# A change to a kernel

A Trainium2 kernel in Tile for eight cores. Each change is traced through the code before it is run; then its result is given, and at the end why.

## The inputs

From the reference program:

~~~python
D_MODEL = 1024
BATCH = 1
SEQ = 1024
DEPTH = 1
N_HEADS = 8
HEAD_DIM = 64
N_KV_HEADS = 2
GROUP = N_HEADS // N_KV_HEADS
ATTN_WIDTH = N_HEADS * HEAD_DIM
KV_WIDTH = 2 * N_KV_HEADS * HEAD_DIM
N_NSA_BRANCHES = 3
CMP_BLOCK = 32
CMP_STRIDE = 16
CMP_HIDDEN = 64
SEL_BLOCK = 64
SEL_TOP_N = 16
WINDOW = 512
Q_BLOCK = 128
POOL_GROUPS = 4
POOL_GROUP_DIM = 128
POOL_WIDTH = POOL_GROUPS * POOL_GROUP_DIM
POOL_WINDOWS = (2, 4, 8, 16)
N_MIXERS = 2
D_FF = 4 * D_MODEL
IN_WIDTH = ATTN_WIDTH + N_NSA_BRANCHES * KV_WIDTH + N_NSA_BRANCHES * N_HEADS + POOL_WIDTH + N_MIXERS * D_MODEL
EPS = 1e-6
NEG = -1e30
FORCE = 1e6
kernel_name = "nsa_pool_gated_hybrid"
_drawn_inputs = setup_float32
def setup_float32(seed: int = 0) -> dict:
    key = jax.random.key(0)
    ks = jax.random.split(key, 16)
    def nrm(k, shape, fan_in):
        return jax.random.normal(k, shape, jnp.float32) * (fan_in ** -0.5)
    def gain(k, shape):
        return 1.0 + 0.02 * jax.random.normal(k, shape, jnp.float32)
    return {
        "x": jax.random.normal(ks[0], (BATCH, SEQ, D_MODEL), jnp.float32),
        "norm1_g": gain(ks[1], (DEPTH, D_MODEL)),
        "w_in": nrm(ks[2], (DEPTH, D_MODEL, IN_WIDTH), D_MODEL),
        "cmp_pe": 0.02 * jax.random.normal(ks[3], (DEPTH, 2, CMP_BLOCK, HEAD_DIM), jnp.float32),
        "cmp_w1": nrm(ks[4], (DEPTH, 2, CMP_BLOCK, HEAD_DIM, CMP_HIDDEN), CMP_BLOCK * HEAD_DIM),
        "cmp_w2": nrm(ks[5], (DEPTH, 2, CMP_HIDDEN, HEAD_DIM), CMP_HIDDEN),
        "w_attn_proj": nrm(ks[6], (DEPTH, ATTN_WIDTH, D_MODEL), ATTN_WIDTH),
        "w_pool": nrm(ks[7], (DEPTH, POOL_GROUPS, POOL_GROUP_DIM, POOL_GROUP_DIM), POOL_GROUP_DIM),
        "pool_scale": gain(ks[8], (DEPTH, POOL_WIDTH)),
        "w_pool_proj": nrm(ks[9], (DEPTH, POOL_WIDTH, D_MODEL), POOL_WIDTH),
        "w_out": nrm(ks[10], (DEPTH, D_MODEL, D_MODEL), D_MODEL),
        "norm2_g": gain(ks[11], (DEPTH, D_MODEL)),
        "w_ff1": nrm(ks[12], (DEPTH, D_MODEL, D_FF), D_MODEL),
        "w_ff2": nrm(ks[13], (DEPTH, D_FF, D_MODEL), D_FF),
        "final_g": gain(ks[14], (D_MODEL,)),
    }
def setup_float32(seed=0):
    import zlib
    import numpy as np
    out = dict(_drawn_inputs(seed))
    spreads = {}
    factors = {'norm1_g': 4.742,
     'cmp_pe': 200.0,
     'pool_scale': 18.338,
     'norm2_g': 13.312,
     'final_g': 23.653}
    for name, (base, spread) in spreads.items():
        noise = np.random.default_rng([zlib.crc32(name.encode()), seed]).standard_normal(out[name].shape)
        drawn = base * np.exp(spread * noise) if base else spread * noise
        out[name] = __import__('jax').numpy.asarray(drawn.astype(out[name].dtype))
    for name, factor in factors.items():
        out[name] = (out[name] * factor).astype(out[name].dtype)
    return out
def setup_inputs():
    return {k: jnp.asarray(v).astype(jnp.bfloat16) for k, v in setup_float32(0).items()}
~~~

## The kernel

This version passes the check below. Parts that the changes do not touch are left out, as marked.

~~~python
from concourse import mybir
import concourse.bass as bass
from concourse.kernels.custom_comms.operand import DstId, remote_transfer
from concourse.libnrt import (
    TRN2_NUM_CORES_PER_NODE as NODE,
    PhysicalAddress,
    get_dma_mask_from_physical,
    logical_to_physical_core_id,
)
BF = mybir.dt.bfloat16
F32 = mybir.dt.float32
ALU = mybir.AluOpType
ACT = mybir.ActivationFunctionType
AX = mybir.AxisListType
ALL = [list(range(8))]
NEGM = -1e30
def input_shard_spec():
    return {"x": (None, ("core_a", "core_b", "hbm"), None)}
def kernel(tc, ins, outs):
    nc = tc.nc
    x_d = ins["x"][0]
    w_in_d = ins["w_in"][0].rearrange("(ko p) c -> p ko c", p=128)
    out_d = outs[0][0]
    from contextlib import ExitStack
    with ExitStack() as es:
        sb = es.enter_context(tc.sbuf_pool(name="sb", bufs=1))
        wp = es.enter_context(tc.sbuf_pool(name="wp", bufs=5))
# ... lines 28 to 30 left out
        pf = es.enter_context(tc.psum_pool(name="pf", bufs=1))
        e1s = es.enter_context(ExitStack())
        e1 = e1s.enter_context(tc.sbuf_pool(name="e1", bufs=1))
        def big():
            return pb.tile([128, 1024], F32, name="big")
        def mm1(dt=F32):
            if dt == BF:
                return pm.tile([128, 1024], BF, name="mm1")
            return pm.tile([128, 512], F32, name="mm1")
        def one(pool, name, dt=F32):
            return pool.tile([128, 1024 if dt == BF else 512], dt, name=name)
        chain = []
        gate = []
        def sync_dep(inst, on, why):
            tc.add_manual_dep(inst.ins, on.ins.name,
                              mybir.DependencyInfo(mybir.DependencyClass.Sync, mybir.DependencyReason.DATA),
                              reason=why)
        def load(out, in_, depth=4):
            i = nc.sync.dma_start(out=out, in_=in_)
            if len(chain) >= depth:
                sync_dep(i, chain[-depth], "load pacing")
            if gate:
                sync_dep(i, gate.pop(), "exchange first")
            chain.append(i)
            return i
# ... lines 56 to 59 left out
        zeros = sb.tile([128, 512], BF, name="zeros")
        nc.vector.memset(zeros[:], 0.0)
        warm = sb.tile([128, 1], F32, name="warm")
        nc.scalar.activation(warm[:], zeros[:, 0:1], ACT.Tanh)
        x_sb = sb.tile([128, 1024], BF, name="x_sb")
        nc.sync.dma_start(out=x_sb[:], in_=x_d)
        gv = sb.tile([20, 128], BF, name="gv")
        nc.sync.dma_start(out=gv[0:8, :], in_=ins["norm1_g"][0].rearrange("(a b) -> a b", b=128))
        wa = e1.tile([128, 8, 1408], BF, name="wa")
# ... lines 69 to 72 left out
        pe_sb = sb.tile([32, 2, 64], BF, name="pe_sb")
        nc.sync.dma_start(out=pe_sb[:], in_=ins["cmp_pe"][0].rearrange("b l d -> l b d"))
        grow = sb.tile([1, 1024], BF, name="grow")
        nc.sync.dma_start(out=grow[:], in_=ins["final_g"][:].unsqueeze(0))
        wpi = sb.tile([128, 8, 408], BF, name="wpi")
        load(wpi[:, 0:2, :], w_in_d[:, 0:2, 1408:1816], depth=9)
        w1 = sb.tile([128, 32, 64], BF, name="w1")
        w2 = sb.tile([128, 64], BF, name="w2")
        w1v = ins["cmp_w1"][0].rearrange("b l d h -> b d l h")
        def keep_warm(n):
            t = one(pf, "fill")
            for _ in range(n):
                nc.tensor.matmul(t[:, 0:512], lhsT=zeros[:, 0:128], rhs=zeros[:], start=True, stop=True)
        keep_warm(4)
        ident = sb.tile([128, 128], BF, name="ident")
        ones = sb.tile([128, 128], BF, name="ones")
        mhalf = sb.tile([128, 1], F32, name="mhalf")
        ii = e1.tile([128, 8, 2], F32, name="ii")
        aug = e1.tile([128, 3, 8, 64], BF, name="aug")
        QKt = sb.tile([128, 8, 400], BF, name="QKt")
        QK = QKt[:, :, 0:384].rearrange("p r (a b) -> p r a b", a=3)
        KC = sb.tile([128, 64], BF, name="KC")
        Tsend = e1.tile([64, 8, 400], BF, name="Tsend")
        Ts = Tsend[:, :, 0:384].rearrange("p r (a b) -> p r a b", a=3)
        Csend = e1.tile([128, 8, 128], BF, name="Csend")
        Nsend = e1.tile([128, 8, 134], BF, name="Nsend")
        C = sb.tile([128, 8, 128], BF, name="C")
        N = sb.tile([128, 8, 134], BF, name="N")
# ... lines 101 to 122 left out
        def aug_T(k):
            t = one(po, "ops", BF) if k == 2 else mm1(BF)
            tv = t[:].rearrange("p (a b) -> p a b", a=8)
            for j in range(8):
                nc.tensor.transpose(tv[64:128, j, :], aug[:, k, j, :], ident[:])
            augT.append(tv)
        aug_T(0)
        aug_T(1)
        gT = sb.tile([128, 20], F32, name="gT")
        sq = e1.tile([128, 1024], BF, name="sq_junk")
        ss = e1.tile([128, 2], F32, name="ss_n1")
# ... lines 134 to 136 left out
        rs1 = e1.tile([128, 1], F32, name="rs_n1")
# ... lines 138 to 141 left out
        xs = e1.tile([128, 1024], BF, name="xs_n1")
        nc.vector.tensor_scalar(xs[:], x_sb[:], rs1[:], None, op0=ALU.mult)
        hT = sb.tile([128, 8, 128], BF, name="hT_n1")
        tg = one(po, "ops", BF)
        nc.tensor.transpose(tg[:, 0:8], gv[0:8, :], ident[0:8, 0:8])
        ta = pb.tile([128, 2048], BF, name="big")[:, 0:640].rearrange("p (a b) -> p a b", a=5)
# ... lines 148 to 157 left out
        tri = sb.tile([128, 128], BF, name="tri")
        nc.gpsimd.affine_select(out=tri[:], in_=zeros[:, 0:128], pattern=[[-1, 128]], compare_op=ALU.is_ge,
                                fill=NEGM, base=0, channel_multiplier=1)
        edg = sb.tile([128, 128], BF, name="edg")
        nc.gpsimd.affine_select(out=edg[:], in_=zeros[:, 0:128], pattern=[[1, 128]], compare_op=ALU.is_gt,
                                fill=NEGM, base=0, channel_multiplier=-1)
        dsel = sb.tile([128, 8], BF, name="dsel")
        nc.gpsimd.memset(dsel[:], 0.0)
        for b in range(2):
            nc.gpsimd.affine_select(out=dsel[96:112, :], in_=dsel[96:112, :], pattern=[[-1, 8]],
                                    compare_op=ALU.not_equal, fill=1.0, base=-8 * b, channel_multiplier=1)
        nc.gpsimd.affine_select(out=KC[64:128, :], in_=ones[64:128, 0:64], pattern=[[-1, 64]], compare_op=ALU.is_equal,
                                fill=0.0, base=-1, channel_multiplier=1)
        nc.gpsimd.iota(KC[64:65, :], pattern=[[16, 64]], base=32, channel_multiplier=0,
                       allow_small_or_imprecise_dtypes=True)
        nc.gpsimd.memset(KC[64:65, 63:64], NEGM)
        QC = sb.tile([128, 1024], BF, name="QC")
        for b in range(2):
            nc.gpsimd.affine_select(out=QC[64:128, b * 512:(b + 1) * 512], in_=zeros[64:128, :], pattern=[[1, 512]],
                                    compare_op=ALU.is_ge, fill=NEGM, base=512 * b - 15, channel_multiplier=-16)
        nc.gpsimd.memset(QC[64:65, :], 1.0)
        VC = sb.tile([128, 65], BF, name="VC")
        nc.gpsimd.memset(VC[:, 64:65], 1.0)
        mx = [sb.tile([128, 2, 8], F32, name=f"mx{i}") for i in range(4)]
        for i in range(4):
            nc.gpsimd.memset(mx[i][:], 0.0)
        def proj_T(t, n, cols):
            for k in range(8):
                nc.tensor.matmul(t[:, n * 128:(n + 1) * 128], lhsT=cols(k), rhs=hT[:, k, :],
                                 start=(k == 0), stop=(k == 7))
            return t[:, n * 128:(n + 1) * 128]
        def put(g, out, in_):
            return (nc.scalar.copy if g else nc.vector.tensor_copy)(out, in_)
        def cols(c):
            return lambda k: wa[:, k, c:c + 128]
        gth = e1.tile([128, 24], F32, name="gth")
        def proj_V(br):
            t = one(po, "ops") if br else one(pf, "fill")
            c, n = ((896, 128), (1152, 152))[br]
            for k in range(8):
                nc.tensor.matmul(t[:, 0:n], lhsT=hT[:, k, :], rhs=wa[:, k, c:c + n], start=(k == 0), stop=(k == 7))
            if br:
                nc.scalar.activation(gth[:], t[:, 128:152], ACT.Tanh, scale=0.5)
            for g in range(2):
                put(br and not g, Nsend[:, 4 * g:4 * g + 4, br * 65:br * 65 + 64],
                    t[:, g * 64:(g + 1) * 64].unsqueeze(1).to_broadcast([128, 4, 64]))
        Kc = e1.tile([64, 2, 2, 128], BF, name="Kc")
# ... lines 205 to 211 left out
        for a in range(2):
            t = big()
            for n in range(2):
                c = a * 256 + n * 128
                proj_T(t, n, cols(c))
            tv = t[:, 0:256].rearrange("p (a b) -> p a b", a=2)
            for z in range(2):
                dst = Ts[:, 4 * a + z:4 * a + 4:2, 0, :]
                if z:
                    lastT = nc.scalar.activation(dst, tv[z * 64:z * 64 + 64], ACT.Copy, scale=0.125)
                else:
                    nc.vector.tensor_scalar(dst, tv[z * 64:z * 64 + 64], 0.125, None, op0=ALU.mult)
        proj_V(0)
        Cc = e1.tile([128, 2, 128], BF, name="Cc")
# ... lines 226 to 232 left out
        u = sb.tile([128, 512], BF, name="u")
        tu = one(pf, "fill")
        for k in range(8):
            nc.tensor.matmul(tu[:, 0:104], lhsT=hT[:, k, :], rhs=wa[:, k, 1304:1408], start=(k == 0), stop=(k == 7))
        nc.scalar.copy(u[:, 0:104], tu[:, 0:104])
        keep_warm(4)
        lastN = nc.vector.tensor_scalar(Nsend[:, :, 130:133], gth[:].rearrange("p (h b) -> p h b", b=3), 0.5, 0.5,
                                        op0=ALU.mult, op1=ALU.add)
        with tc.collective(replica_groups=ALL, shared_outs=[QKt[0:64], C[:], N[:]], sems=3) as cc:
            pat = "R p S f -> S p R f"
            cc.remote_dma_broadcast_einops(QKt[0:64], Tsend[:], remote_sem=cc.sems[2], rearrange=pat)
            cc.remote_dma_broadcast_einops(C[:], Csend[:], remote_sem=cc.sems[0], rearrange=pat)
            cc.remote_dma_broadcast_einops(N[:], Nsend[:], remote_sem=cc.sems[1], rearrange=pat)
            cc.wait_inc(cc.sems[2], 16, acquire=[QKt[0:64]])
            cc.wait_inc(cc.sems[0], 16, acquire=[C[:]])
            cc.wait_inc(cc.sems[1], 16, acquire=[N[:]])
        gate.append(lastC)
        load(wpi[:, 2:5, :], w_in_d[:, 2:5, 1408:1816], depth=9)
        load(wpi[:, 5:8, :], w_in_d[:, 5:8, 1408:1816], depth=9)
        gate.append(lastN)
        for b in range(2):
            load(w1[b * 64:b * 64 + 64, :, :], w1v[b], depth=9)
        load(w2[:], ins["cmp_w2"][0].rearrange("b h e -> (b h) e"), depth=9)
        uall = sb.tile([128, 8, 64], BF, name="uall")
        us = sb.tile([128, 8, 64], BF, name="us")
        uh = sb.tile([128, 64], BF, name="uh")
        def u_proj():
            t = one(pf, "fill")
            for k in range(8):
                nc.tensor.matmul(t[:, 0:408], lhsT=hT[:, k, :], rhs=wpi[:, k, :], start=(k == 0), stop=(k == 7))
                if k % 2:
                    yield
            nc.scalar.copy(u[:, 104:512], t[:, 0:408])
            yield
            t = one(pf, "fill")
            for g in range(4):
                nc.tensor.matmul(t[:, g * 16:(g + 1) * 16], lhsT=u[:, g * 128:(g + 1) * 128], rhs=bhs[:, g, :],
                                 start=True, stop=True)
            nc.scalar.copy(uh[:], t[:, 0:64])
            with tc.collective(replica_groups=ALL, shared_outs=[uall[:]], sems=1) as cc:
                cc.remote_dma_broadcast_einops(uall[:], uh[:], remote_sem=cc.sems[0], repeat="R p f -> S p R f")
                cc.wait_inc(cc.sems[0], 16, acquire=[uall[:]])
        WIN = (2, 4, 8, 16)
        rec = sb.tile([128, 16], F32, name="rec")
        for c in range(16):
            nc.gpsimd.memset(rec[:, c:c + 1], 1.0 / (c + 1))
        bhs = sb.tile([128, 4, 16], BF, name="bhs")
        nc.gpsimd.memset(bhs[:], 0.0)
        for g, w in enumerate(WIN):
            nc.gpsimd.memset(bhs[96:128, g, :], 1.0 / w)
            nc.gpsimd.affine_select(out=bhs[96:128, g, :], in_=bhs[96:128, g, :], pattern=[[-1, 16]],
                                    compare_op=ALU.is_ge, fill=0.0, base=w - 1 - 32, channel_multiplier=1)
        bms = sb.tile([128, 4, 128], BF, name="bms")
        for g, w in enumerate(WIN):
            nc.gpsimd.memset(bms[:, g, :], 1.0 / w)
            nc.gpsimd.affine_select(out=bms[:, g, :], in_=bms[:, g, :], pattern=[[-1, 128]],
                                    compare_op=ALU.is_ge, fill=0.0, base=w - 1, channel_multiplier=1)
        nc.gpsimd.affine_select(out=bms[:], in_=bms[:], pattern=[[0, 4], [1, 128]], compare_op=ALU.is_ge, fill=0.0,
                                base=0, channel_multiplier=-1)
        two = sb.tile([128, 128], BF, name="two")
        nc.gpsimd.tensor_scalar(two[:], ident[:], 2.0, None, op0=ALU.mult)
        rat = sb.tile([128, 4, 16], F32, name="rat")
        nc.gpsimd.memset(rat[:], 0.0)
        self_ = sb.tile([128, 9], F32, name="self_")
        def select():
            for b in range(2):
                nc.vector.tensor_copy(self_[b * 64:b * 64 + 64, :], QKt[0:64, 0, 385:394])
            for g, w in enumerate(WIN):
                nc.vector.tensor_scalar(rat[:, g, 0:w], rec[:, 0:w], float(w), -1.0, op0=ALU.mult, op1=ALU.add)
            nc.vector.tensor_scalar(rat[:], rat[:], self_[:, 8:9], 1.0, op0=ALU.mult, op1=ALU.add)
            nc.vector.tensor_tensor(bms[:, :, 0:16], bms[:, :, 0:16], rat[:], op=ALU.mult)
            nc.vector.tensor_tensor(bms[:], bms[:], ident[:].unsqueeze(1).to_broadcast([128, 4, 128]),
                                    op=ALU.subtract)
        def halo_sel():
            nc.vector.tensor_tensor(us[:], uall[:], self_[:, 0:8].unsqueeze(2).to_broadcast([128, 8, 64]), op=ALU.mult)
        wpl = sb.tile([128, 4, 128], BF, name="wpl")
        wpp = sb.tile([128, 4, 1024], BF, name="wpp")
        wap = sb.tile([128, 4, 1024], BF, name="wap")
        wmg = []
        for m in (1, 0):
            w = wp.tile([128, 8, 1024], BF, name="wbig")
            for q in range(8):
                c = 1816 + m * 1024 + (q // 2) * 256
                k = q % 2 * 4
                load(w[:, k:k + 4, (q // 2) * 256:(q // 2 + 1) * 256], w_in_d[:, k:k + 4, c:c + 256])
            wmg.append(w)
            if m:
                load(wpl[:], ins["w_pool"][0].rearrange("g c d -> c g d"))
                for q in range(4):
                    load(wpp[:, q:q + 1, :],
                         ins["w_pool_proj"][0].rearrange("(g c) d -> c g d", c=128)[:, q:q + 1, :])
        for q in range(4):
            load(wap[:, q:q + 1, :], ins["w_attn_proj"][0].rearrange("(g c) d -> c g d", c=128)[:, q:q + 1, :])
        def load_big(src_fn, name="wbig"):
            w = wp.tile([128, 8, 1024], BF, name=name)
            for q in range(8):
                load(w[:, q:q + 1, :], src_fn(q))
            return w
        wo = load_big(lambda q: ins["w_out"][0].rearrange("(ko p) c -> p ko c", p=128)[:, q:q + 1, :])
        f1v = ins["w_ff1"][0].rearrange("(ko p) c -> p ko c", p=128)
        f2v = ins["w_ff2"][0].rearrange("(j p) c -> p j c", p=128)
        wf1 = [load_big(lambda q, m=m: f1v[:, q:q + 1, m * 1024:(m + 1) * 1024]) for m in range(4)]
        wf2 = [wp.tile([128, 8, 1024], BF, name="wbig") for _ in range(4)]
        PC = ((0, 512), (512, 768), (768, 1024))
        for c0, c1 in PC:
            n = 1024 // (c1 - c0)
            for m in range(4):
                for q in range(8 // n):
                    load(wf2[m][:, q * n:(q + 1) * n, c0:c1], f2v[:, m * 8 + q * n:m * 8 + (q + 1) * n, c0:c1])
        e1s.close()
        e2s = es.enter_context(ExitStack())
        e2 = e2s.enter_context(tc.sbuf_pool(name="e2", bufs=1, reuse_waits="tile"))
        Cf = C[:].rearrange("p r t -> p (r t)")
        hg = e2.tile([128, 64], BF, name="hg")
        nc.vector.memset(hg[:, 63:64], 0.0)
        peb = sb.tile([128, 1], F32, name="peb")
        def compress():
# ... lines 350 to 354 left out
            nc.scalar.copy(peb[:], t[:, 64:65])
            yield
            t = mm1()
            for l in range(32):
# ... lines 359 to 362 left out
            hx = e2.tile([128, 64], F32, name="hx")
            nc.scalar.activation(hx[:, 0:63], t[:, 0:63], ACT.Identity, bias=peb[:])
            yield
            h2_ = e2.tile([128, 64], F32, name="h2_")
            nc.vector.tensor_tensor(h2_[:, 0:63], hx[:, 0:63], hx[:, 0:63], op=ALU.mult)
            nc.vector.tensor_scalar(h2_[:, 0:63], h2_[:, 0:63], 0.044715, 1.0, op0=ALU.mult, op1=ALU.add)
            nc.vector.tensor_tensor(h2_[:, 0:63], h2_[:, 0:63], hx[:, 0:63], op=ALU.mult)
            yield
            nc.scalar.activation(h2_[:, 0:63], h2_[:, 0:63], ACT.Tanh, scale=0.7978845608028654)
            yield
            nc.vector.scalar_tensor_tensor(hg[:, 0:63], h2_[:, 0:63], 1.0, hx[:, 0:63], op0=ALU.add, op1=ALU.mult)
            yield
            t = mm1()
            nc.tensor.matmul(t[0:64, 0:64], lhsT=w2[0:64, :], rhs=hg[0:64, :], start=True, stop=True)
            t2 = mm1()
            for z in range(2):
                nc.tensor.matmul(t2[z * 64:z * 64 + 64, 64:128], lhsT=hg[64:128, :], rhs=w2[64:128, :], start=True,
                                 stop=True)
            nc.scalar.activation(KC[0:64, :], t[0:64, 0:64], ACT.Copy, scale=0.5)
            nc.scalar.activation(VC[:, 0:64], t2[:, 64:128], ACT.Copy, scale=0.5)
            yield
        slope = sb.tile([128, 1], F32, name="slope")
        nc.vector.tensor_copy(slope[64:68, :], QKt[0:4, 0, 384:385])
        nc.vector.tensor_scalar(QK[64:68, :, 0, :], QK[64:68, :, 0, :], slope[64:68, :], None, op0=ALU.mult)
        KR = 128
        def q_cmp():
            nc.vector.tensor_copy(QC[0:64, :].rearrange("p (a b) -> p a b", a=8), QK[0:64, :, 0, :])
            nc.vector.tensor_scalar(QC[64:65, :], QC[64:65, :], slope[64:65, :], None, op0=ALU.mult)
        o_all = sb.tile([128, 8, 64], BF, name="o_all")
        ocw = e2.tile([128, 8, 64], F32, name="ocw")
        def cmp_attn():
            S = big()
# ... lines 395 to 398 left out
            mc = e2.tile([128, 8], F32, name="mc")
            nc.vector.tensor_reduce(mc[:], Sv, axis=AX.X, op=ALU.max)
            nc.vector.tensor_scalar(mc[:], mc[:], -1e20, None, op0=ALU.max)
            sc = e2.tile([128, 8, 64], F32, name="sc")
            nc.vector.tensor_tensor(sc[:], Sv, mc[:].unsqueeze(2).to_broadcast([128, 8, 64]), op=ALU.subtract)
            yield
            Pc = e2.tile([128, 512], BF, name="Pc")
            nc.scalar.activation(Pc[:], sc[:].rearrange("p a b -> p (a b)"), ACT.Exp)
            yield
            t = mm1(BF)
            for a in range(4):
                nc.tensor.transpose(t[:, a * 128:(a + 1) * 128], Pc[:, a * 128:(a + 1) * 128], ident[:])
            PcT = e2.tile([128, 4, 128], BF, name="PcT")
# ... lines 412 to 418 left out
            rc = e2.tile([128, 8], F32, name="rc")
# ... lines 420 to 426 left out
        def max_pass(hf):
            for jj in range(2):
                i = hf * 2 + jj
                if i < 4:
                    S = big()
                    n = i + 1
                    for br in range(2):
                        o = br * 512
                        nc.tensor.matmul(S[:, o:o + n * 128], lhsT=QK[0:KR, i, 0, :], rhs=QK[0:KR, 0:n, 1 + br, :],
                                         start=True, stop=False)
                        nc.tensor.matmul(S[:, o + i * 128:o + n * 128], lhsT=ident[:], rhs=tri[:], start=False, stop=True)
                    nc.vector.tensor_reduce(mx[hf][:, :, i], S[:].rearrange("p (b f) -> p b f", b=2)[:, :, 0:n * 128],
                                            axis=AX.X, op=ALU.max)
                    if jj:
                        nm = sb.tile([128, 16], BF, name=f"nm{hf}")
                        nc.vector.tensor_scalar(nm[:], mx[hf][:].rearrange("p a b -> p (a b)"), -1e20, -1.0,
                                                op0=ALU.max, op1=ALU.mult)
                    yield
                    continue
                for br in range(2):
                    k0 = 0 if br == 0 else max(0, i - 4)
                    S = big()
                    n = i + 1 - k0
                    for c0 in range(0, n, 4):
                        cn = min(4, n - c0)
                        last = c0 + cn == n
                        edge = br == 1 and c0 == 0 and i >= 4
                        nc.tensor.matmul(S[:, c0 * 128:(c0 + cn) * 128], lhsT=QK[0:KR, i, 0, :],
                                         rhs=QK[0:KR, k0 + c0:k0 + c0 + cn, 1 + br, :], start=True,
                                         stop=not (last or edge))
                        if last:
                            nc.tensor.matmul(S[:, (n - 1) * 128:n * 128], lhsT=ident[:], rhs=tri[:], start=False,
                                             stop=not edge)
                        if edge:
                            nc.tensor.matmul(S[:, 0:128], lhsT=ident[:], rhs=edg[:], start=False, stop=True)
                    nc.vector.tensor_reduce(mx[hf][:, br, i:i + 1], S[:, 0:n * 128], axis=AX.X, op=ALU.max)
                    if jj and br:
                        nm = sb.tile([128, 16], BF, name=f"nm{hf}")
                        nc.vector.tensor_scalar(nm[:], mx[hf][:].rearrange("p a b -> p (a b)"), -1e20, -1.0,
                                                op0=ALU.max, op1=ALU.mult)
                    yield
            t = mm1(BF)
            nc.tensor.transpose(t[96:112, 0:128], nm[:], ident[:], tile_position=(0, 96))
            nc.vector.tensor_tensor(
                QK[96:112, hf * 2:hf * 2 + 2, 0, :],
                t[96:112, 0:128].unsqueeze(1).to_broadcast([16, 2, 128]),
                dsel[96:112, hf * 2:hf * 2 + 2].unsqueeze(2).to_broadcast([16, 2, 128]), op=ALU.mult)
            yield
        wsum = []
        last_pv = [None]
        def exp_pass(hf):
            q_lo = hf * 2
            got = []
            for br in range(2):
                segs = []
                for kt in range(0, q_lo + 2):
                    a = max(kt, q_lo)
                    b = q_lo + 1 if br == 0 else min(q_lo + 1, kt + 4)
                    if a <= b:
                        segs.append((kt, a, b + 1))
                banks = []
                for s in sorted(segs, key=lambda s: s[1] - s[2]):
                    for bk in banks:
                        if sum(z[2] - z[1] for z in bk) + s[2] - s[1] <= 4:
                            bk.append(s)
                            break
                    else:
                        banks.append([s])
                P = e2.tile([128, len(banks) * 512], BF, name=f"P{hf}{br}")
                where = {}
                for b0, bk in enumerate(banks):
                    S = mm1()
# ... lines 499 to 515 left out
                    nc.scalar.activation(P[:, b0 * 512:b0 * 512 + off], S[:, 0:off], ACT.Exp)
                    yield
                got.append(where)
            ops = one(po, "ops")
            ov = ops[:, 0:260].rearrange("p (a b c) -> p a b c", a=2, b=2)
            for z in range(2):
# ... lines 522 to 528 left out
            rl = e2.tile([128, 2, 2], F32, name=f"rl{hf}")
            nc.vector.reciprocal(rl[:], ov[:, :, :, 64])
            nc.vector.tensor_tensor(rl[:], rl[:], N[:, q_lo:q_lo + 2, 131:133], op=ALU.mult)
            wt = e2.tile([128, 2, 2, 64], F32, name=f"wt{hf}")
            nc.vector.tensor_tensor(wt[:], ov[:, :, :, 0:64], rl[:].unsqueeze(3).to_broadcast([128, 2, 2, 64]),
                                    op=ALU.mult)
            nc.vector.tensor_tensor(wt[:, :, 0, :], wt[:, :, 0, :], wt[:, :, 1, :], op=ALU.add)
            wsum.append((q_lo, wt))
            last_pv[0] = pv
        def flush(eng=nc.vector):
            while wsum:
                q_lo, wt = wsum.pop(0)
                eng.tensor_tensor(o_all[:, q_lo:q_lo + 2, :], wt[:, :, 0, :], ocw[:, q_lo:q_lo + 2, :],
                                        op=ALU.add)
        th = sb.tile([128, 2, 8, 128], BF, name="th")
        late_fill = [lambda: one(pf, "fill")]
        def merge_gate(m, c4):
            t = late_fill[0]()
            for c in range(4):
                for k in range(8):
                    nc.tensor.matmul(t[:, c * 128:(c + 1) * 128],
                                     lhsT=wmg[1 - m][:, k, (c4 * 4 + c) * 128:(c4 * 4 + c + 1) * 128],
                                     rhs=hT[:, k, :], start=(k == 0), stop=(k == 7))
                if c == 3:
                    nc.scalar.activation(th[:, m, c4 * 4:c4 * 4 + 4, :].rearrange("p a b -> p (a b)"), t[:, 0:512],
                                         ACT.Tanh, scale=0.5)
                yield
        bb = sb.tile([128, 8, 128], BF, name="bb")
        def pool_branch():
            t = one(pf, "fill")
            for g in range(4):
                nc.tensor.matmul(t[:, g * 128:(g + 1) * 128], lhsT=u[:, g * 128:(g + 1) * 128], rhs=bms[:, g, :],
                                 start=True, stop=True)
            halo = one(po, "ops")
            for R in range(8):
                nc.tensor.matmul(halo[:, 0:64], lhsT=ident[:], rhs=us[:, R, :], start=(R == 0), stop=(R == 7))
            hs = sb.tile([128, 4, 16], F32, name="hs")
            nc.scalar.copy(hs[:].rearrange("p a b -> p (a b)"), halo[:, 0:64])
            pT = sb.tile([128, 4, 128], BF, name="pT")
            tv = t[:, 0:512].rearrange("p (a b) -> p a b", a=4)
            nc.scalar.copy(pT[:, :, 16:128], tv[:, :, 16:128])
            nc.vector.tensor_tensor(pT[:, :, 0:16], tv[:, :, 0:16], hs[:], op=ALU.add)
            yield
            yield
            t = one(pf, "fill")
            for g in range(4):
                nc.tensor.matmul(t[:, g * 128:(g + 1) * 128], lhsT=wpl[:, g, :], rhs=pT[:, g, :], start=True, stop=True)
            yp = sb.tile([128, 4, 128], BF, name="yp")
            nc.vector.tensor_tensor(yp[:], t[:, 0:512].rearrange("p (a b) -> p a b", a=4),
                                    gT[:, 16:20].unsqueeze(2).to_broadcast([128, 4, 128]), op=ALU.mult)
            yield
            yield
            for q in range(2):
                t = one(pf, "fill")
                for c in range(4):
                    for g in range(4):
                        nc.tensor.matmul(t[:, c * 128:(c + 1) * 128], lhsT=wpp[:, g, (q * 4 + c) * 128:(q * 4 + c + 1) * 128],
                                         rhs=yp[:, g, :], start=(g == 0), stop=(g == 3))
                nc.vector.scalar_tensor_tensor(bb[:, q * 4:q * 4 + 4, :], th[:, 1, q * 4:q * 4 + 4, :], 1.0,
                                               t[:, 0:512].rearrange("p (a b) -> p a b", a=4), op0=ALU.add, op1=ALU.mult)
                yield
        def run(*streams):
            streams = [iter(x) for x in streams]
            while streams:
                for x in list(streams):
                    if next(x, run) is run:
                        streams.remove(x)
        def weave(*streams):
            nxt = sorted((lo + (i + 0.5) / n * (hi - lo) + 1e-4 * k, k)
                         for k, (x, n, lo, hi) in enumerate([(*s_, 1)[:4] for s_ in streams]) for i in range(n))
            for _, k in nxt:
                next(streams[k][0], None)
        def some(x, n):
            for _ in range(n):
                if next(x, run) is run:
                    return
                yield
        def late(n, x):
            for _ in range(n):
                yield
            yield from x
        def fillers():
            yield from merge_gate(1, 0)
            yield from merge_gate(1, 1)
            late_fill[0] = big
            yield from merge_gate(0, 0)
            yield from merge_gate(0, 1)
        fill = fillers()
        m = [max_pass(q) for q in range(4)]
        e = [exp_pass(q) for q in range(4)]
        t = one(pf, "fill", BF)
        nc.tensor.transpose(t[:, 0:20], gv[:], ident[0:20, 0:20])
        nc.scalar.copy(gT[:, 8:20], t[:, 8:20])
        peT = sb.tile([128, 32], BF, name="peT")
        t = one(pf, "fill", BF)
        nc.tensor.transpose(t[:, 0:32], pe_sb[:].rearrange("l b d -> l (b d)"), ident[0:32, 0:32])
        nc.scalar.copy(peT[:], t[:, 0:32])
        streams = {"u": u_proj(), "c": compress(), "a": cmp_attn(), "p": pool_branch(), "f": fill}
        for q in range(4):
            streams[f"m{q}"] = m[q]
            streams[f"e{q}"] = e[q]
        calls = {"w": lambda: keep_warm(1), "Q": q_cmp, "S": select, "F": flush, "H": halo_sel}
        def play(score):
            for x in score.split():
                if x in calls:
                    calls[x]()
                else:
                    next(streams[x], None)
        play("m0 w m0 w m1 w m0 w m1 u u e0 m2 u e0 u m1 m2 e0 u e1 m2 c e1 m2 u e1 m3 c m2 e1 Q m3 c e2 e1 m3 c e2"
             " m3 c e2 e2 c m3 a e2 f f a e2 f a e2 f S a F e3 f e3 f e3 H f e3 f e3 f e3 f e3 p f e3")
        flush()
        om = sb.tile([128, 8, 64], BF, name="om")
        with tc.collective(replica_groups=ALL, shared_outs=[om[:]], sems=1) as cc:
            cc.remote_dma_broadcast_einops(om[:], o_all[:], remote_sem=cc.sems[0], rearrange="R p S f -> S p R f")
            cc.wait_inc(cc.sems[0], 16, acquire=[om[:]])
        e2s.close()
        lt = es.enter_context(tc.sbuf_pool(name="lt", bufs=1, reuse_waits="tile"))
        fg = sb.tile([128, 1024], BF, name="fg")
        def gains():
            t = big()
            for q in range(2):
                nc.tensor.matmul(t[:, q * 512:(q + 1) * 512], lhsT=ones[0:1, :], rhs=grow[:, q * 512:(q + 1) * 512],
                                 start=True, stop=True)
            nc.scalar.copy(fg[:], t[:])
        run(streams["p"], fill)
        gains()
        order.close()
        oT = lt.tile([128, 4, 128], BF, name="oT")
        t = mm1(BF)
        tv = t[:, 0:512].rearrange("p (a b) -> p a b", a=4)
        omf = om[:].rearrange("p a b -> p (a b)")
        for g in range(4):
            nc.tensor.transpose(tv[:, g, :], omf[:, g * 128:(g + 1) * 128], ident[:])
        nc.vector.tensor_copy(oT[:], tv)
        yT = lt.tile([128, 8, 128], BF, name="yT")
        for q in range(2):
            t = mm1()
            tv = t[:, 0:512].rearrange("p (a b) -> p a b", a=4)
            for c in range(4):
                for g in range(4):
                    nc.tensor.matmul(tv[:, c, :], lhsT=wap[:, g, (q * 4 + c) * 128:(q * 4 + c + 1) * 128],
                                     rhs=oT[:, g, :], start=(g == 0), stop=(g == 3))
            ya = lt.tile([128, 4, 128], BF, name=f"ya{q}")
            nc.vector.scalar_tensor_tensor(ya[:], th[:, 0, q * 4:q * 4 + 4, :], 1.0, tv, op0=ALU.add, op1=ALU.mult)
            nc.vector.tensor_tensor(yT[:, q * 4:q * 4 + 4, :], ya[:], bb[:, q * 4:q * 4 + 4, :], op=ALU.add)
        pc = ((0, 512), (512, 768), (768, 1024))
        xp = [one(po, "ops"), one(pf, "fill"), big()]
        for p, (c0, c1) in zip(xp, pc):
            nc.tensor.matmul(p[:, 0:c1 - c0], lhsT=two[:], rhs=x_sb[:, c0:c1], start=True, stop=False)
        for kh in range(2):
            for p, (c0, c1) in zip(xp, pc):
                for k in range(kh * 4, kh * 4 + 4):
                    nc.tensor.matmul(p[:, 0:c1 - c0], lhsT=yT[:, k, :], rhs=wo[:, k, c0:c1], start=False, stop=(k == 7))
        x2 = lt.tile([128, 1024], F32, name="x2")
        x2b = lt.tile([128, 1024], BF, name="x2b")
        for n, (p, (c0, c1)) in enumerate(zip(xp, pc)):
            if n == 1:
                nc.scalar.activation(x2b[:, c0:c1], p[:, 0:c1 - c0], ACT.Copy, scale=0.5)
            else:
                nc.vector.tensor_scalar(x2b[:, c0:c1], p[:, 0:c1 - c0], 0.5, None, op0=ALU.mult)
        h2T = lt.tile([128, 8, 128], BF, name="h2T")
        ta = mm1(BF)[:, 0:512].rearrange("p (a b) -> p a b", a=4)
        tb = [mm1(BF)[:, 0:256].rearrange("p (a b) -> p a b", a=2),
              pb.tile([128, 2048], BF, name="big")[:, 0:256].rearrange("p (a b) -> p a b", a=2)]
        for k in range(8):
            nc.tensor.transpose(ta[:, k, :] if k < 4 else tb[k // 2 - 2][:, k % 2, :], x2b[:, k * 128:(k + 1) * 128],
                                ident[:])
        nc.vector.tensor_tensor(h2T[:, 0:4, :], ta, gT[:, 8:12].unsqueeze(2).to_broadcast([128, 4, 128]), op=ALU.mult)
        for k in (4, 5):
            nc.scalar.activation(h2T[:, k, :], tb[0][:, k - 4, :], ACT.Copy, scale=gT[:, 8 + k:9 + k])
        nc.vector.tensor_tensor(h2T[:, 6:8, :], tb[1], gT[:, 14:16].unsqueeze(2).to_broadcast([128, 2, 128]),
                                op=ALU.mult)
        for p, (c0, c1) in zip(xp, pc):
            nc.scalar.activation(x2[:, c0:c1], p[:, 0:c1 - c0], ACT.Copy, scale=0.5)
        def sumsq(src, n, out, eng):
            sq = lt.tile([128, 512], BF, name="sqj")
            if eng is nc.scalar:
                nc.scalar.activation(sq[:, 0:n], src, ACT.Square, scale=1.0 / 32, accum_out=out)
            else:
                nc.vector.scalar_tensor_tensor(sq[:, 0:n], src, 1.0 / 1024, src, op0=ALU.mult, op1=ALU.mult,
                                               accum_out=out)
        ss2 = lt.tile([128, 2], F32, name="ss2")
        r2 = lt.tile([128, 1], F32, name="r2")
        for q in range(2):
            sumsq(x2[:, q * 512:(q + 1) * 512], 512, ss2[:, q:q + 1], nc.vector)
        nc.vector.tensor_scalar(r2[:], ss2[:, 0:1], ss2[:, 1:2], 1e-6, op0=ALU.add, op1=ALU.add)
        nc.vector.reciprocal(r2[:], r2[:])
        fT = lt.tile([128, 32, 128], BF, name="fT")
        for j4 in range(8):
# ... lines 718 to 725 left out
            fr = lt.tile([128, 512], BF, name=f"fr{j4 % 2}")
# ... lines 727 to 733 left out
        x3 = lt.tile([128, 1024], F32, name="x3")
        ss3 = lt.tile([128, 4], F32, name="ss3")
        xg = [lt.tile([128, c1 - c0], BF, name=f"xg{c0}") for c0, c1 in PC]
        ssum = lt.tile([128, 1], F32, name="ssum")
        for n, (c0, c1) in enumerate(PC):
            acc = big()
            for j in range(32):
                nc.tensor.matmul(acc[:, 0:c1 - c0], lhsT=fT[:, j, :], rhs=wf2[j // 8][:, j % 8, c0:c1], start=(j == 0),
                                 stop=(j == 31))
            nc.vector.scalar_tensor_tensor(x3[:, c0:c1], acc[:, 0:c1 - c0], r2[:], x2[:, c0:c1], op0=ALU.mult,
                                           op1=ALU.add)
            if n < 2:
                sumsq(x3[:, c0:c1], c1 - c0, ss3[:, n:n + 1], nc.scalar)
            else:
                sumsq(x3[:, c0:c1], c1 - c0, ss3[:, 2:3], nc.scalar)
                nc.scalar.activation(ssum[:], ss3[:, 2:3], ACT.Sqrt, bias=ss3[:, 3:4])
            nc.vector.tensor_tensor(xg[n][:, 0:c1 - c0], x3[:, c0:c1], fg[:, c0:c1], op=ALU.mult)
            if n == 1:
                nc.vector.tensor_scalar(ss3[:, 3:4], ss3[:, 0:1], ss3[:, 1:2], 1e-6, op0=ALU.add, op1=ALU.add)
        nc.vector.reciprocal(ssum[:], ssum[:])
        order.close()
        ev = lt.tile([128, 8, 1024], BF, name="ev")
        evs = lt.tile([128, 8], F32, name="evs")
        nc.gpsimd.memset(ev[:], 0.0)
        nc.gpsimd.memset(evs[:], 1.0)
        nodes = [[logical_to_physical_core_id(lg, par, trn_type="TRN2") for lg in range(NODE)] for par in range(2)]
        with tc.collective(replica_groups=ALL, shared_outs=[ev[:], evs[:]], sems=3) as cc:
            for arm in tc.SwitchCoreId([mybir.EngineType.Pool], n=NODE if nodes[0] == nodes[1] else 4 * NODE):
                phys = nodes[arm.node_id_4 & 1]
                lg = phys.index(arm.pa.phys)
# ... lines 764 to 767 left out
                    def to0(h, src, dst):
                        return remote_transfer(dst_ids=[DstId(rid=pa.rid, pnc=pa.pnc)], dma_engine_mask=masks[r],
                                               remote_sem=cc.sems[h].sem, src=src, dst=dst)
# ... lines 771 to 773 left out
                else:
                    n = sum(bin(m).count("1") for m in masks[1:])
                    cc.wait_entry_barrier(synchronizes=[ev[:], evs[:]])
                    for h, (c0, c1) in enumerate(PC):
                        cc.wait_inc(cc.sems[h], n * (2 if h == 2 else 1),
                                    acquire=[ev[:, 1:8, c0:c1]] + ([evs[:, 1:8]] if h == 2 else []))
        outr = out_d.rearrange("(r p) f -> p r f", r=8)
        ob = wp.tile([128, 8, 1024], BF, name="wbig")
# ... lines 782 to 788 left out
~~~

## The check

Each version is built for the chip and then run in the instruction-level simulator with its race detector on. The run must end, and the outputs must be finite and agree with the reference within bounds. A version can fail by a data race, a semaphore race, a deadlock, NaN or inf, wrong values, a read of memory that it has not written, or a refusal by the build. The simulator fills memory that was never written with NaN and refuses most reads of bytes that still belong to an earlier tile. Tile gives a tile its slot at its first write; tiles of one tag take their slots in the order in which the code first writes them, while other ready work may be reordered; a deadlock over slots is found when the kernel is built.

## Change 1, to the kernel above

~~~diff
--- before.py
+++ after.py
@@ -247,6 +247,7 @@
             cc.wait_inc(cc.sems[0], 16, acquire=[C[:]])
             cc.wait_inc(cc.sems[1], 16, acquire=[N[:]])
         gate.append(lastC)
+        pid = nc.sync.partition_id()
         load(wpi[:, 2:5, :], w_in_d[:, 2:5, 1408:1816], depth=9)
         load(wpi[:, 5:8, :], w_in_d[:, 5:8, 1408:1816], depth=9)
         gate.append(lastN)
@@ -308,19 +309,17 @@
         wpl = sb.tile([128, 4, 128], BF, name="wpl")
         wpp = sb.tile([128, 4, 1024], BF, name="wpp")
         wap = sb.tile([128, 4, 1024], BF, name="wap")
-        wmg = []
-        for m in (1, 0):
-            w = wp.tile([128, 8, 1024], BF, name="wbig")
-            for q in range(8):
-                c = 1816 + m * 1024 + (q // 2) * 256
-                k = q % 2 * 4
-                load(w[:, k:k + 4, (q // 2) * 256:(q // 2 + 1) * 256], w_in_d[:, k:k + 4, c:c + 256])
-            wmg.append(w)
-            if m:
-                load(wpl[:], ins["w_pool"][0].rearrange("g c d -> c g d"))
-                for q in range(4):
-                    load(wpp[:, q:q + 1, :],
-                         ins["w_pool_proj"][0].rearrange("(g c) d -> c g d", c=128)[:, q:q + 1, :])
+        wsel = sb.tile([128, 8, 256], BF, name="wsel")
+        for q in range(2):
+            load(wsel[:, q * 4:q * 4 + 4, :], w_in_d[:, q * 4:q * 4 + 4, bass.ds(pid * 256 + 1816, 256)])
+        load(wpl[:], ins["w_pool"][0].rearrange("g c d -> c g d"))
+        for q in range(4):
+            load(wpp[:, q:q + 1, :], ins["w_pool_proj"][0].rearrange("(g c) d -> c g d", c=128)[:, q:q + 1, :])
+        hall = wp.tile([128, 8, 1024], BF, name="wbig")
+        with tc.collective(replica_groups=ALL, shared_outs=[hall[:]], sems=1) as cc:
+            cc.remote_dma_broadcast_einops(hall[:], hT[:].rearrange("p a b -> p (a b)"), remote_sem=cc.sems[0],
+                                           repeat="R p f -> S p R f")
+            cc.wait_inc(cc.sems[0], 16, acquire=[hall[:]])
         for q in range(4):
             load(wap[:, q:q + 1, :], ins["w_attn_proj"][0].rearrange("(g c) d -> c g d", c=128)[:, q:q + 1, :])
         def load_big(src_fn, name="wbig"):
@@ -540,19 +539,27 @@
                 q_lo, wt = wsum.pop(0)
                 eng.tensor_tensor(o_all[:, q_lo:q_lo + 2, :], wt[:, :, 0, :], ocw[:, q_lo:q_lo + 2, :],
                                         op=ALU.add)
-        th = sb.tile([128, 2, 8, 128], BF, name="th")
-        late_fill = [lambda: one(pf, "fill")]
-        def merge_gate(m, c4):
-            t = late_fill[0]()
-            for c in range(4):
-                for k in range(8):
-                    nc.tensor.matmul(t[:, c * 128:(c + 1) * 128],
-                                     lhsT=wmg[1 - m][:, k, (c4 * 4 + c) * 128:(c4 * 4 + c + 1) * 128],
-                                     rhs=hT[:, k, :], start=(k == 0), stop=(k == 7))
-                if c == 3:
-                    nc.scalar.activation(th[:, m, c4 * 4:c4 * 4 + 4, :].rearrange("p a b -> p (a b)"), t[:, 0:512],
-                                         ACT.Tanh, scale=0.5)
-                yield
+        th = sb.tile([128, 8, 256], BF, name="th")
+        gsend = e2.tile([128, 8, 256], BF, name="gsend")
+        def th_of(m, q):
+            return th[:].rearrange("p r f -> p (r f)")[:, (m * 8 + q * 4) * 128:(m * 8 + q * 4 + 4) * 128].rearrange(
+                "p (a b) -> p a b", a=4)
+        def merge_gates():
+            for ct in range(2):
+                for z in range(2):
+                    t = big() if ct else one(pf, "fill")
+                    for k in range(8):
+                        nc.tensor.matmul(t[:, 0:512], lhsT=wsel[:, k, ct * 128:(ct + 1) * 128],
+                                         rhs=hall[:, z * 4:z * 4 + 4, k * 128:(k + 1) * 128], start=(k == 0), stop=(k == 7))
+                        if k == 7:
+                            nc.scalar.activation(gsend[:, z * 4:z * 4 + 4, ct * 128:(ct + 1) * 128],
+                                                 t[:, 0:512].rearrange("p (a b) -> p a b", a=4), ACT.Tanh, scale=0.5)
+                        if k % 2:
+                            yield
+        def send_gates():
+            with tc.collective(replica_groups=ALL, shared_outs=[th[:]], sems=1) as cc:
+                cc.remote_dma_broadcast_einops(th[:], gsend[:], remote_sem=cc.sems[0], rearrange="R p S f -> S p R f")
+                cc.wait_inc(cc.sems[0], 16, acquire=[th[:]])
         bb = sb.tile([128, 8, 128], BF, name="bb")
         def pool_branch():
             t = one(pf, "fill")
@@ -584,7 +591,7 @@
                     for g in range(4):
                         nc.tensor.matmul(t[:, c * 128:(c + 1) * 128], lhsT=wpp[:, g, (q * 4 + c) * 128:(q * 4 + c + 1) * 128],
                                          rhs=yp[:, g, :], start=(g == 0), stop=(g == 3))
-                nc.vector.scalar_tensor_tensor(bb[:, q * 4:q * 4 + 4, :], th[:, 1, q * 4:q * 4 + 4, :], 1.0,
+                nc.vector.scalar_tensor_tensor(bb[:, q * 4:q * 4 + 4, :], th_of(1, q), 1.0,
                                                t[:, 0:512].rearrange("p (a b) -> p a b", a=4), op0=ALU.add, op1=ALU.mult)
                 yield
         def run(*streams):
@@ -607,13 +614,7 @@
             for _ in range(n):
                 yield
             yield from x
-        def fillers():
-            yield from merge_gate(1, 0)
-            yield from merge_gate(1, 1)
-            late_fill[0] = big
-            yield from merge_gate(0, 0)
-            yield from merge_gate(0, 1)
-        fill = fillers()
+        fill = merge_gates()
         m = [max_pass(q) for q in range(4)]
         e = [exp_pass(q) for q in range(4)]
         t = one(pf, "fill", BF)
@@ -627,7 +628,7 @@
         for q in range(4):
             streams[f"m{q}"] = m[q]
             streams[f"e{q}"] = e[q]
-        calls = {"w": lambda: keep_warm(1), "Q": q_cmp, "S": select, "F": flush, "H": halo_sel}
+        calls = {"w": lambda: keep_warm(1), "Q": q_cmp, "S": select, "F": flush, "H": halo_sel, "G": send_gates}
         def play(score):
             for x in score.split():
                 if x in calls:
@@ -635,7 +636,7 @@
                 else:
                     next(streams[x], None)
         play("m0 w m0 w m1 w m0 w m1 u u e0 m2 u e0 u m1 m2 e0 u e1 m2 c e1 m2 u e1 m3 c m2 e1 Q m3 c e2 e1 m3 c e2"
-             " m3 c e2 e2 c m3 a e2 f f a e2 f a e2 f S a F e3 f e3 f e3 H f e3 f e3 f e3 f e3 p f e3")
+             " m3 c e2 e2 c m3 a e2 f f a e2 f a e2 f S a F f e3 f f e3 f f e3 H f f e3 f e3 f f G e3 p e3 e3")
         flush()
         om = sb.tile([128, 8, 64], BF, name="om")
         with tc.collective(replica_groups=ALL, shared_outs=[om[:]], sems=1) as cc:
@@ -650,7 +651,7 @@
                 nc.tensor.matmul(t[:, q * 512:(q + 1) * 512], lhsT=ones[0:1, :], rhs=grow[:, q * 512:(q + 1) * 512],
                                  start=True, stop=True)
             nc.scalar.copy(fg[:], t[:])
-        run(streams["p"], fill)
+        run(streams["p"])
         gains()
         order.close()
         oT = lt.tile([128, 4, 128], BF, name="oT")
@@ -669,7 +670,7 @@
                     nc.tensor.matmul(tv[:, c, :], lhsT=wap[:, g, (q * 4 + c) * 128:(q * 4 + c + 1) * 128],
                                      rhs=oT[:, g, :], start=(g == 0), stop=(g == 3))
             ya = lt.tile([128, 4, 128], BF, name=f"ya{q}")
-            nc.vector.scalar_tensor_tensor(ya[:], th[:, 0, q * 4:q * 4 + 4, :], 1.0, tv, op0=ALU.add, op1=ALU.mult)
+            nc.vector.scalar_tensor_tensor(ya[:], th_of(0, q), 1.0, tv, op0=ALU.add, op1=ALU.mult)
             nc.vector.tensor_tensor(yT[:, q * 4:q * 4 + 4, :], ya[:], bb[:, q * 4:q * 4 + 4, :], op=ALU.add)
         pc = ((0, 512), (512, 768), (768, 1024))
         xp = [one(po, "ops"), one(pf, "fill"), big()]
~~~

### Trace

1. The hunks, in order.
- `pid = nc.sync.partition_id()` on the sync queue, after the Q/C/N exchange.
- `wmg` (two `wbig` tiles, 16 loads) goes; `wsel` [128, 8, 256] in `sb` arrives with two loads at a register offset. `hall` [128, 8, 1024] takes a `wbig` slot and is filled by a new collective with one semaphore, sourced from `hT`.
- `th` becomes [128, 8, 256]. `gsend` [128, 8, 256] is added in `e2`. `merge_gate` becomes the generator `merge_gates` (tags `fill` and `big`). `send_gates` is a new collective. `th_of` is a view of `th`.
- `pool_branch` and the `ya` lines read `th_of(1, q)` and `th_of(0, q)`.
- `fillers` goes; `fill = merge_gates()`. `calls` gains `G`. The second line of the score changes.
- `run(streams["p"], fill)` becomes `run(streams["p"])`.

2. Are the columns in range? The width is 512 + 768 + 24 + 512 + 2048 = 3864, and the mixer part begins at 1816. For pid 0 the slice is 1816 to 2072; for pid 3 it is 2584 to 2840; for pid 7 it is 3608 to 3864, the exact end. Each load has 128 partitions, 4 values of ko and 256 contiguous columns, into `wsel[:, 0:4]` and then `wsel[:, 4:8]`. All of `wsel` is written before use. The load is a plain bf16 DMA on the sync queue, with no cast or accumulate.

3. Is `hall` laid out as the matmul reads it? The source is `hT` flattened, f = k*128 + t, and `repeat="R p f -> S p R f"` puts core R's copy at `hall[:, R, :]`. The operand `hall[:, z*4:z*4+4, k*128:(k+1)*128]` is 4 cores by 128 tokens, 512 columns, for K-tile k. The weight is `wsel[:, k, ct*128:(ct+1)*128]`, 128 columns. The output `t[:, 0:512]` is 2 KiB of fp32, one bank. `cc.wait_inc(cc.sems[0], 16, acquire=[hall[:]])` stands between arrival and those reads. The shapes agree.

4. Does `th_of` name the right gate? On core S, `th[p, R, ct*128 + t]` is core R's `gsend[p, S, ct*128 + t]`, which is gate column R*256 + ct*128 + p. Flattened, the 128-wide block is 2R + ct. Mixer 0 has blocks 0 to 7 and mixer 1 has 8 to 15; `(m * 8 + q * 4) * 128` picks blocks 0, 4, 8 and 12 as starts. The first, R=0 ct=0, is block 0; the last, R=7 ct=1, is block 15. The mapping matches the old `th[:, m, c]`, assuming that the rank in the group of `range(8)` equals `pid`.

5. Slots of `wbig`, five of them. Order: `hall`, `wo`, `wf1[0]`, `wf1[1]`, `wf1[2]`; then `wf1[3]` needs the slot of `hall`. The release of `hall` depends on the `merge_gates` matmuls, which need `wsel`, loaded earlier. `wf2[0]` needs the slot of `wo`, whose readers need `om`, `wap` and `th`, none of which waits on `wf2`. No cycle appears among these printed edges.

6. Space. `th` is 8*256*2 = 4096 bytes, as before. `wsel` adds 4096 to `sb` and `gsend` adds 4096 to `e2`. The printed tiles come to about 72 KB in `sb`, 82 KB in `wp` and, in the later phase, about 47 KB in `lt`: roughly 201 KB against about 213 KB usable. The growth is small.

7. Tag `fill` has one slot. Is another user between the parts of a `merge_gates` tile? `u` is called six times, and its four yields in the loop plus one after the copy mean that the sixth call ends it, before the first `f`. `p` first runs after all `f` tokens. So no second `fill` tile is opened between the first `f` and the eighth, when the second `fill` tile is finished.

8. How many resumptions does `merge_gates` need? For each (ct, z) the loop runs k = 0 to 7 and `if k % 2: yield` stops at k = 1, 3, 5, 7: four yields. Four tiles give 16. The ACT line runs at `k == 7`, before that tile's fourth yield. So tile 1 (ct 0, z 0) is complete on call 4, tile 2 on call 8, tile 3 (ct 1, z 0) on call 12, and tile 4 (ct 1, z 1) only on call 16.

9. How many `f` tokens precede `G`? The first line of the score has none. In the second line: `f f` gives 2, `a e2 f` 3, `a e2 f` 4, then after `S a F`, `f` 5, `e3 f f` 7, `e3 f f` 9, `e3 H f f` 11, `e3 f` 12, `e3 f f` 14, then `G`. After `G` come `e3 p e3 e3`, with no `f`. The count is 14, not 16.

10. Is the remainder driven elsewhere? The old score held only 11 `f` tokens for 16 yields, and `run(streams["p"], fill)` exhausted the rest. The new line is `run(streams["p"])`. No other printed line advances `fill`, and even a later drain would come after `G` in the code. Calls 15 and 16 never take place.

11. What is then missing? Call 13 issues k = 0 and 1 for tile 4, call 14 issues k = 2 and 3. The matmuls k = 4 to 7 are never issued, so the group never gets `stop`, and the activation into `gsend[:, 4:8, 128:256]` is never issued. That is 4*128 of the 2048 columns, a quarter of the tile, on every core.

12. Does anything else write those bytes under the name `gsend`? Its only printed writer is the activation in `merge_gates`; there is no memset. The omitted lines that precede its creation cannot write it, and the omitted ranges afterwards belong to other functions and phases that are unchanged by the diff. Tile orders an access after recorded writers; here there is no writer for that quarter, so no wait can help.

13. Who reads it? `cc.remote_dma_broadcast_einops(th[:], gsend[:], ...)` sends the whole tile. On each core the slices for destinations S = 4 to 7, columns 128 to 256, are unwritten. `e2` opens after `e1s.close()`, so these bytes are either left from an `e1` tile such as `wa` or never written at all. The simulator refuses the first and has NaN in the second. On cores 4 to 7 the odd blocks of `th` would then reach `bb` and `ya`.

14. Other neighbours: `e3` occurs eight times in both scores, so `exp_pass(3)` is driven equally. `p` first reads `th` after `G` in program order, and the `wait_inc` acquires `th`. These parts hold; the inner yields of `exp_pass` are not needed here.

15. Weighing. The certain fault is the short score: 14 resumptions for 16 yields, with the drain removed. It happens on every schedule and on all cores, and its first sign is the send's read of the unwritten quarter of `gsend`. NaN in the output would follow only if the read itself were let through, and plain wrong values only if stale bytes were let through. The register-offset load and the new slot order remain unproven in the builder, but show no fault. The expected result is a failure by a read of memory that the version has not written.

Verdict before the run: it reads memory that it has not written, or goes out of bounds (chance of passing: 3 in 100).

### Result

The version read memory that it had not written, or went out of bounds.

~~~text
concourse.bass_interp.WorkerFailure: Worker process crashed during simulation: 1 (exit code 1), 2 (exit code 1), 7 (exit code 1)
Worker 1 raised RuntimeError: Attempt to read data for sbuf tensor gsend_589 (id: 76) accessed memory that's potentially conflicting with
- wa_125 (line 68, id: 10)
(The other workers' errors are in this exception's `raised`, and on stderr.)
~~~

## Trying a fix

Steps 8 to 13 found this fault. The message, with its other workers' errors cut, has worker 1 refused a read of `gsend_589` where `wa_125` (line 68) conflicts. Two more `f` tokens must precede `G`, because a later drain would follow the send.

~~~diff
--- before.py
+++ after.py
@@ -637,5 +637,5 @@
                     next(streams[x], None)
         play("m0 w m0 w m1 w m0 w m1 u u e0 m2 u e0 u m1 m2 e0 u e1 m2 c e1 m2 u e1 m3 c m2 e1 Q m3 c e2 e1 m3 c e2"
-             " m3 c e2 e2 c m3 a e2 f f a e2 f a e2 f S a F f e3 f f e3 f f e3 H f f e3 f e3 f f G e3 p e3 e3")
+             " m3 c e2 e2 c m3 a e2 f f a e2 f a e2 f S a F f e3 f f e3 f f e3 H f f e3 f f e3 f f f G e3 p e3 e3")
         flush()
         om = sb.tile([128, 8, 64], BF, name="om")
~~~

The tokens before `G` become 2 + 1 + 1 + 1 + 2 + 2 + 2 + 2 + 3 = 16, so the fourth activation precedes the send and all of `gsend` is written. `e3` still occurs eight times and `p` once, and no tile is added. The remaining risk is a fault behind the first one: the new `th` exchange, its block order, or the `wbig` slots. The trace found none of these. Chance of passing: 86 in 100.

The patched version passed the check.

The run confirms that 16 `f` tokens before `G` close the fault and that no second one shows in the check; the patched version was not run on a chip. The patch cures the fault and gives up no part of the change, though the count in the score stays bound by hand to the yields of `merge_gates`. `run(fill)` at the head of `send_gates` would be another place to mend.

## Why change 1 failed

A generator's body runs only as far as it is resumed; that rule is Python's, while the message gives only the refusal. Before the change, `run(streams["p"], fill)` protected these lines: it finished the 16 yields, of which the old score supplied 11. A chip would be harmed: the code never issues the write, so cores 4 to 7 would receive undefined gates for the odd blocks (not run).

The trace in hindsight. No step that the verdict rests on is false. The end of step 7 is loose as worded: the fifth `f` opens the second `fill` tile of `merge_gates` itself, and what holds is that no other printed user opens one there. Steps 8 to 11 decided it. Step 13 allowed either bytes of `wa` or memory never written; the message shows the first. Step 12 partly rested on left-out lines, taken not to write `gsend`; the result agrees. The doubts of step 15 about the register-offset load and the slot order of `wbig` are settled as far as build and simulator go, since the patched version keeps those lines and passes. The space of step 6 was accepted by the build, since the failing version reached the simulator. Nothing there is shown for a chip.

To carry over. When a change replaces a generator, edits the score that resumes it or drops a later drain, count the resumptions that each of its writes needs against those that come before the first reader of what it writes.
